# A change to a kernel

A Trainium2 kernel in raw Bass. Each change is traced through the code before it is run; then its result is given, and at the end why.

## The inputs

From the reference program:

~~~python
D_MODEL = 1024
BATCH = 1
SEQ = 256
DEPTH = 2
HEAD_DIM = 64
N_ATTN_HEADS = 8
N_SGU_GROUPS = 8
ATTN_WIDTH = N_ATTN_HEADS * HEAD_DIM
SGU_WIDTH = N_SGU_GROUPS * HEAD_DIM
MIX_WIDTH = ATTN_WIDTH + SGU_WIDTH
IN_COLS = 3 * ATTN_WIDTH + N_ATTN_HEADS + 2 * SGU_WIDTH
Q_BLOCK = 128
CHUNK = 128
D_FF_DENSE = 2816
N_EXPERTS = 8
TOP_K = 2
D_FF_EXPERT = 3584
N_MOD = 6
EPS = 1e-6
N_DENSE = (DEPTH + 1) // 2
N_MOE = DEPTH // 2
kernel_name = "hybrid_fox_sgu_moe_block"
_drawn_inputs = setup_inputs
def setup_inputs(seed: int = 0) -> dict:
    key = jax.random.key(seed)
    ks = jax.random.split(key, 24)
    f32 = jnp.float32
    D = D_MODEL
    def nrm(k, shape, scale):
        return jax.random.normal(k, shape, f32) * scale
    def gain(k, shape):
        return 1.0 + 0.02 * jax.random.normal(k, shape, f32)
    return {
        "x": jax.random.normal(ks[0], (BATCH, SEQ, D), f32),
        "c": jax.random.normal(ks[1], (BATCH, D), f32),
        "w_ada": nrm(ks[2], (DEPTH, D, N_MOD * D), 0.1 * D ** -0.5),
        "b_ada": nrm(ks[3], (DEPTH, N_MOD * D), 0.01),
        "g_pre_mix": gain(ks[4], (DEPTH, D)),
        "g_post_mix": gain(ks[5], (DEPTH, D)),
        "g_pre_ffn": gain(ks[6], (DEPTH, D)),
        "g_post_ffn": gain(ks[7], (DEPTH, D)),
        "w_in": nrm(ks[8], (DEPTH, D, IN_COLS), D ** -0.5),
        "b_forget": jax.random.uniform(ks[9], (DEPTH, N_ATTN_HEADS), f32, 1.0, 5.0),
        "g_v": gain(ks[10], (DEPTH, SGU_WIDTH)),
        "w_spatial": nrm(ks[11], (DEPTH, N_SGU_GROUPS, CHUNK, CHUNK), 0.5 * CHUNK ** -0.5),
        "b_spatial": 1.0 + nrm(ks[12], (DEPTH, N_SGU_GROUPS, CHUNK), 0.1),
        "g_out_attn": gain(ks[13], (DEPTH, ATTN_WIDTH)),
        "g_out_sgu": gain(ks[14], (DEPTH, SGU_WIDTH)),
        "w_out": nrm(ks[15], (DEPTH, MIX_WIDTH, D), MIX_WIDTH ** -0.5),
        "w_gate_up_dense": nrm(ks[16], (N_DENSE, D, 2 * D_FF_DENSE), D ** -0.5),
        "w_down_dense": nrm(ks[17], (N_DENSE, D_FF_DENSE, D), D_FF_DENSE ** -0.5),
        "w_router": nrm(ks[18], (N_MOE, D, N_EXPERTS), D ** -0.5),
        "w_gate_up_exp": nrm(ks[19], (N_MOE, N_EXPERTS, D, 2 * D_FF_EXPERT), D ** -0.5),
        "w_down_exp": nrm(ks[20], (N_MOE, N_EXPERTS, D_FF_EXPERT, D), D_FF_EXPERT ** -0.5),
    }
def setup_inputs(seed=0):
    import zlib
    import numpy as np
    out = dict(_drawn_inputs(seed))
    spreads = {}
    factors = {'g_v': 2.96}
    for name, (base, spread) in spreads.items():
        noise = np.random.default_rng([zlib.crc32(name.encode()), seed]).standard_normal(out[name].shape)
        drawn = base * np.exp(spread * noise) if base else spread * noise
        out[name] = __import__('jax').numpy.asarray(drawn.astype(out[name].dtype))
    for name, factor in factors.items():
        out[name] = (out[name] * factor).astype(out[name].dtype)
    return out
~~~

## The kernel

This version passes the check below. Parts that the changes do not touch are left out, as marked.

~~~python
from contextlib import ExitStack
import concourse.bass as bass
from concourse import mybir
F32 = mybir.dt.float32
F32R = mybir.dt.float32r
BF16 = mybir.dt.bfloat16
I32 = mybir.dt.int32
ALU = mybir.AluOpType
ACT = mybir.ActivationFunctionType
AX_X = mybir.AxisListType.X
P = 128
RAW = 6
# ... lines 13 to 28 left out
def hybrid_fox_sgu_moe(nc, x, c, w_ada, b_ada, g_pre_mix, g_post_mix, g_pre_ffn, g_post_ffn,
                       w_in, b_forget, g_v, w_spatial, b_spatial, g_out_attn, g_out_sgu, w_out,
                       w_gate_up_dense, w_down_dense, w_router, w_gate_up_exp, w_down_exp, out):
    _, T, D = x.shape
    DEPTH = w_ada.shape[0]
# ... lines 34 to 38 left out
    E = w_router.shape[2]
    FE = w_down_exp.shape[2]
    KC = D // P
    NT = T // P
    AC = AW // P
    HALF = 512
    TPC = HALF // P
    DT = FD // P
    ET = FE // P
    SE = FE // HALF
    SD = -(-DT // TPC)
    QSCALE = float(DH) ** -0.5
    assert KC * HALF == 2 * PIECE and DEPTH == 2 and T == 2 * P and D == 1024 and FE % HALF == 0
    def dense_tiles(s):
        return min(TPC, DT - s * TPC)
# ... lines 54 to 92 left out
    with ctx:
        def sb(name, shape, dt=F32):
            return ctx.enter_context(nc.sbuf_tensor(name, shape, dt))
        def sem(name):
            return ctx.enter_context(nc.semaphore(name))
# ... lines 98 to 104 left out
        x_sb = sb("x_sb", [P, NT, D])
        row = sb("row", [P, 2, D])
# ... lines 107 to 111 left out
        vec = sb("vec", [P, 2, P])
# ... lines 113 to 115 left out
        w_r = sb("w_r", [P, KC, E])
        b_f = sb("b_f", [P, H])
        c_act = sb("c_act", [P, KC])
        NR = 7
        ss = sb("ss", [P, DEPTH * NR, NT])
        ms = sb("ms", [P, DEPTH * NR, NT])
        rstd = sb("rstd", [P, DEPTH * NR, NT])
# ... lines 123 to 131 left out
        lg = sb("lg", [P, NT, E])
        lmax = sb("lmax", [P, NT])
        rank = sb("rank", [P, NT, E])
        sel = sb("sel", [P, NT, E])
        gate = sb("gate", [P, NT, E + 1])
        gden = sb("gden", [P, NT])
        posm = sb("posm", [P, NT, E + 1])
        wide = sb("wide", [1, E], I32)
# ... lines 140 to 161 left out
        hT = at(16, 8).rearrange("p (k t) -> p k t", k=KC)
# ... lines 163 to 173 left out
        before = at(53.5, 0.25).rearrange("p (a b) -> p a b", a=E)
        cmp1 = at(54, 0.5).rearrange("p (i a b) -> p i a b", i=NT, a=E)
        cmp2 = at(54.5, 0.5).rearrange("p (i a b) -> p i a b", i=NT, a=E)
        tmp_e = at(16, 8).rearrange("p (i d) -> p i d", i=NT)
        ps = ctx.enter_context(nc.psum_tensor("ps", [P, 8, 512], F32))
        def bank(b, n=1):
            return ps[:, b:b + n, :].rearrange("p b n -> p (b n)")
# ... lines 181 to 184 left out
        hTf_act = sem("hTf_act")
        hTf_dve = sem("hTf_dve")
# ... lines 187 to 198 left out
        small_landed = sem("small_landed")
# ... lines 200 to 208 left out
        vec_ready = sem("vec_ready")
        c_ready = sem("c_ready")
        ada_out = sem("ada_out")
        ada_done = sem("ada_done")
# ... lines 213 to 215 left out
        ss_ready = sem("ss_ready")
# ... lines 217 to 220 left out
        x_new = sem("x_new")
# ... lines 222 to 241 left out
        s_ready = sem("s_ready")
        pv_ps = sem("pv_ps")
        attn_raw = sem("attn_raw")
        attn_ready = sem("attn_ready")
        mix_ps = sem("mix_ps")
# ... lines 247 to 253 stand in the diff
        htok_act = sem("htok_act")
        htok_dve = sem("htok_dve")
        logit_ps = sem("logit_ps")
        lmax_ready = sem("lmax_ready")
        gexp_ready = sem("gexp_ready")
# ... lines 259 to 270 left out
        yacc_done = sem("yacc_done")
        NORM_MIX, SV, ATTN, SGU, POST_MIX, NORM_FFN, POST_FFN = range(NR)
        rows0, r0 = {}, 0
        for name, ap, n in (("c", c, KC), ("g_pre_mix", g_pre_mix, DEPTH * KC), ("g_pre_ffn", g_pre_ffn, DEPTH * KC),
# ... lines 275 to 279 left out
        NB = DEPTH * 6 * KC
        assert R0 <= P and NB <= P
        def col(name, layer, k, n=1):
            at0 = rows0[name][1] + layer * (rows0[name][2] // DEPTH) + k
            return vec[:, 0, at0:at0 + n]
        def b_ada_col(layer, kind, k, n):
            at0 = (layer * 6 + kind) * KC + k
            return vec[:, 1, at0:at0 + n]
        def raw3(slot, w=HALF):
            return raw[:, slot, :].rearrange("p (k n) -> p k n", n=HALF)[:, :, 0:w]
        def shaped(t, slot, key):
            if key[-3] == "down":
                return t[:, slot, :].rearrange("p (k n) -> p k n", n=D)
            w = P * dense_tiles(key[2]) if key[0] == "ffn" else HALF
# ... lines 294 to 298 left out
        def write_hi(act, key):
# ... lines 300 to 303 left out
            act.activation(shaped(w_hi, m % STAGED, key), shaped(raw, slot, key), ACT.Copy).then_inc(hi_ready, 1)
# ... lines 305 to 315 left out
        def products_done(eng, key):
            m, part = staged_index(key)
            eng.wait_ge(used, m + 1 + part)
# ... lines 319 to 322 left out
        ACT_BANKS = (0, 2)
        DVE_BANKS = (1, 3)
# ... lines 325 to 335 left out
        def _(sp):
            in_col = {"q": 0, "k": AW, "v": 2 * AW, "u": 3 * AW + H, "s": 4 * AW + H}
            def source(key):
# ... lines 339 to 351 left out
                if kind == "down":
                    return w_down_dense[0, a + h * 2 * P:a + (h + 1) * 2 * P, :]
                w = P * dense_tiles(s)
# ... lines 355 to 359 left out
            for n, key in enumerate(stream):
                if n == 2:
                    sp.dma_start(x_sb[:, :, :], x[0].rearrange("(i p) d -> p i d", p=P)).then_inc(x_landed, 16)
# ... lines 363 to 366 left out
            with sp.Fori(0, E) as e:
                for j, (kind, s, h) in enumerate(expert_order):
                    n = N0 + j
                    sp.wait_ge(raw_used, n - RAW + 1 + e * PE_)
                    if kind == "down":
# ... lines 372 to 376 left out
                    sp.dma_start(shaped(raw, n % RAW, ("exp", e, kind, s, h)),
                                 src.rearrange("a (k p) n -> p (a k) n", p=P)).then_inc(landed[n % RAW], 16)
            for i in range(NT):
                sp.wait_ge(x_new, NT * 3 + i + 1)
                sp.dma_start(out[0, i * P:(i + 1) * P, :], x_sb[:, i, :]).then_inc(out_stored, 16)
# ... lines 382 to 388 stand in the diff
            def load_row(which, layer):
                src = (g_post_mix, g_post_ffn)[which]
                act.dma_start(row[:, which, :], src[layer:layer + 1, :].to_broadcast([P, D])).then_inc(row_landed[which], 16)
            def load_seed(n):
                _, layer, kind, half = gate_order[n]
                a = kind * D + half * HALF
                act.dma_start(ada_seed[0:1, n % 2, :], b_ada[layer:layer + 1, a:a + HALF]).then_inc(seed_landed[n % 2], 16)
# ... lines 396 to 410 stand in the diff
                    kw = {} if bias is None else {"bias": bias}
                    if 2 * request + i:
                        act.wait_ge(ss_ready, 2 * request + i)
                    act.activation(junk[:, 0:src.shape[1]], src, ACT.Square, accum_out=ss[:, request, i:i + 1], **kw).then_inc(ss_ready, 1)
                return one
            done = [0]
            def advance(key):
                while done[0] <= staged_at[key]:
                    write_hi(act, staged_keys[done[0]])
                    done[0] += 1
            def input_squares(n, layer, ffn):
                sq = squares(lambda i: (x_sb[:, i, :], None))
                for i in range(NT):
                    if n == 0:
                        act.wait_ge(x_landed, 16)
                    else:
# ... lines 427 to 445 stand in the diff
                return lambda kc: (col("g_out_attn", layer, kc) if kc < AC else col("g_out_sgu", layer, kc - AC), None)
            def silu(step, B, w, key):
                products_done(act, key)
                act.wait_ge(act_ready, step)
                for b in range(B):
                    a = act.activation(sil[:, b, 0:w], bank(2 * b)[:, 0:w], ACT.Silu)
                a.then_inc(sil_ready, 1)
            def act_hi(step, B, w, tbank, c0=0):
                act.wait_ge(T_ps, step + 1)
                for b in range(B):
                    a = act.activation(actT_hi[:, 0:w // P, c0 + b * P:c0 + (b + 1) * P], bank(tbank(b))[:, 0:w].rearrange("p (t n) -> p t n", n=P), ACT.Copy)
                a.then_inc(actT_hi_ready, 1)
# ... lines 458 to 466 stand in the diff
                    src = bank(4 + m).rearrange("p (a t) -> p a t", a=2)
                    for r in range(2):
                        a = act.activation(qz[64 * r:64 * r + 64, 4 * m + r:4 * m + r + 3:2, :], src[64 * r:64 * r + 64], ACT.Copy, scale=QSCALE)
                a.then_inc(qk_ready, 1)
                advance(("in", L, "v", 1))
                products_done(act, ("in", L, "k", 1))
                act.activation(kT, bank(6, 2).rearrange("p (a t) -> p a t", a=AC), ACT.Copy).then_inc(k_ready, 1)
# ... lines 474 to 476 left out
                act.activation(fz[:, 3, :], fz[:, 3, :], ACT.Ln, bias=1.0).then_inc(lnz_ready, 1)
                advance(("in", L, "s", 0))
                for qb, S in enumerate((S0, S1)):
                    act.wait_ge(max_ready, 2 * L + qb + 1)
                    for h in range(H):
                        a = act.activation(S[:, h, :], S[:, h, :], ACT.Exp, bias=nmax[:, qb, h:h + 1], accum_out=psums[:, qb, h:h + 1])
                    a.then_inc(exp_ready, 1)
                    if qb == 0:
                        advance(("in", L, "s", 1))
                products_done(act, ("in", L, "u", 1))
                for i in range(NT):
                    act.activation(u_sb[:, i, :], bank(6 + i), ACT.Gelu_apprx_tanh).then_inc(gelu_ready, 1)
                products_done(act, ("in", L, "s", 1))
                for i in range(NT):
                    act.activation(s_sb[:, i, :], bank(4 + i), ACT.Gelu_apprx_tanh, accum_out=ssum[:, i:i + 1]).then_inc(gelu_ready, 1)
                for n in range(0, 6, 2):
                    act.wait_ge(PT_ps, 6 * L + n + 1)
                    b = (0, 1, 2, 3, 6, 7)[n]
                    act.activation(PT[:, 4 * n:4 * n + 4, :], bank(b).rearrange("p (a t) -> p a t", t=P), ACT.Copy).then_inc(PT_act, 1)
                act.wait_ge(mean_ready, L + 1)
                sq = squares(lambda i: (s_sb[:, i, :], nmean[:, i:i + 1]))
                for i in range(NT):
                    sq(i, L * NR + SV)
                advance(("out", L, 0, 0))
                sq = squares(lambda i: (attn[:, i, :], None))
                for i in range(NT):
                    act.wait_ge(attn_raw, 2 * L + i + 1)
                    sq(i, L * NR + ATTN)
                sq = squares(lambda i: (sgu[:, i, :], None))
                for i in range(NT):
                    act.wait_ge(sgu_raw, 2 * L + i + 1)
                    sq(i, L * NR + SGU)
                input_parts(3 * L + 1, branch_gain(L), (mT_ps, 4 * L))
                advance(("out", L, 1, 1))
                if L == 0:
                    load_forget(1)
# ... lines 513 to 520 stand in the diff
                act.wait_ge(ada_done, 10 if L == 0 else len(ada_order))
                input_parts(3 * L + 2, modulation(L, 1), (xT_ready, 8 * L + 4))
                if L == 0:
                    load_row(0, 1)
                    load_seed(2)
                    load_seed(3)
                    order = ffn_order(SD, lambda s: dense_tiles(s) // 2)
                    for j, (kind, s, h) in enumerate(order):
                        advance(("ffn", kind, s, h))
                        for kind, s, h in ((order[j - STAGED + 1],) if j >= STAGED - 1 else ()) if j < len(order) - 1 else order[j - STAGED + 1:]:
                            w = P * dense_tiles(s)
                            if kind == "up" and h == 1:
                                silu(s, NT, w, ("ffn", "up", s, 1))
                                if s == 0:
                                    act_hi(s, NT, w, lambda b: 2 * b + 1)
                            if kind == "down" and h == dense_tiles(s) // 2 - 1 and s < SD - 1:
                                act_hi(s + 1, NT, P * dense_tiles(s + 1), lambda b: 2 * b + 1)
                                if s == 0:
# ... lines 539 to 548 stand in the diff
                    load_seed(6)
                    load_seed(7)
            act.wait_ge(htok_ps, 1)
            act.activation(htok[:, 0, :], bank(0, 2), ACT.Copy).then_inc(htok_act, 1)
            act.wait_ge(lmax_ready, 1)
            for i in range(NT):
                a = act.activation(gate[:, i, 0:E], lg[:, i, :], ACT.Exp, bias=lmax[:, i:i + 1])
            a.then_inc(gexp_ready, 1)
            def gathered(e, first):
                act.wait_ge(gath_ps, e + 1)
                for b in range(2):
                    act.activation(slots(hT_hi, b, 0), bank(first + b).rearrange("p (k t) -> p k t", t=P), ACT.Copy).then_inc(hT_hi_ready, 1)
            def expert(e, B, last):
                order, step0 = expert_order, SD + e * SE
                if B == 2:
                    act.wait_ge(second_ps, e + 1)
                    for b in range(2):
                        a = act.activation(slots(hT_hi, b, 1), bank(2 + b).rearrange("p (k t) -> p k t", t=P), ACT.Copy)
# ... lines 567 to 569 left out
                for j, (kind, s, h) in enumerate(order):
                    if j >= AHEAD:
                        write_hi(act, ("exp", e, kind, s, h))
                    for kind, s, h in ((order[j - STAGED + 1],) if j >= STAGED - 1 else ()) if j < PE_ - 1 else order[j - STAGED + 1:]:
# ... lines 574 to 581 left out
                        if kind == "down" and s < SE - 1 and h == B - 1:
# ... lines 583 to 585 left out
                products_done(act, ("exp", e, "down", SE - 1, 1))
                for b in range(B):
                    a = act.activation(ye[:, b, 0:HALF], bank(4 + 2 * b), ACT.Copy)
# ... lines 589 to 604 left out
            with act.Fori(0, E - 1) as e:
                routed(e, False)
            routed(E - 1, True)
            for i in range(NT):
                act.wait_ge(yacc_done, NT * E + i + 1)
                squares(lambda i: (yacc[:, i, :], None))(i, NR + POST_FFN)
        @block.gpsimd
        def _(pool):
            links = [0]
            def link(ins):
                links[0] += 1
                ins.then_inc(pool_seq, 1)
                pool.wait_ge(pool_seq, links[0])
# ... lines 618 to 620 left out
            link(nc.gpsimd.memset(ada_seed[:, :, :], 0.0))
# ... lines 622 to 627 left out
            link(nc.gpsimd.memset(neg_pick, 0.0))
            nc.gpsimd.affine_select(out=neg_pick, in_=neg_pick, compare_op=ALU.not_equal, fill=-1.0, base=0,
                                    pattern=[[-1, H], [0, P]], channel_multiplier=1).then_inc(consts, 1)
            def inverse(request):
                pool.wait_ge(ms_ready, request + 1)
                nc.gpsimd.tensor_tensor(rstd[:, request, :], ms[:, request, :], neg_half[:, :], ALU.pow).then_inc(rstd_ready, 1)
            for L in range(DEPTH):
# ... lines 635 to 640 left out
                inverse(L * NR + NORM_MIX)
# ... lines 642 to 646 left out
                for request in (SV, ATTN, SGU, POST_MIX, NORM_FFN):
                    inverse(L * NR + request)
                if L == 0:
                    inverse(POST_FFN)
            nc.gpsimd.iota(iota, pattern=[[1, T]], base=0, channel_multiplier=0, allow_small_or_imprecise_dtypes=True)
            nc.gpsimd.affine_select(out=tri_strict, in_=ones[:, :], compare_op=ALU.is_gt, fill=0.0, base=0,
                                    pattern=[[1, P]], channel_multiplier=-1)
            nc.gpsimd.affine_select(out=before, in_=ones[:, 0:E * E].rearrange("p (a b) -> p a b", a=E), compare_op=ALU.is_gt,
                                    fill=0.0, base=0, pattern=[[1, E], [-1, E]], channel_multiplier=0).then_inc(moe_consts, 1)
            inverse(NR + POST_FFN)
        @block.vector
        def _(dve):
            links = [0]
            def link(ins):
                links[0] += 1
                ins.then_inc(dve_seq, 1)
                dve.wait_ge(dve_seq, links[0])
            V = nc.vector
            dve.wait_ge(vecT, 1)
            V.tensor_copy(vec[:, 0, 0:R0], bank(0)[:, 0:R0])
            V.tensor_copy(vec[:, 1, 0:NB], bank(0)[:, P:P + NB]).then_inc(vec_ready, 1)
            def ada_sum(key):
                n = ada_order.index(key[:4])
                h = key[4]
                if n == 0 and h == 0:
                    dve.wait_ge(c_ready, 1)
# ... lines 673 to 676 left out
                for k in range(KC // 2):
                    kc = h * KC // 2 + k
                    if kc == 0 and key[:4] in gate_order:
                        m = gate_order.index(key[:4])
                        dve.wait_ge(seed_landed[m % 2], 16 * (m // 2 + 1))
                        ins = V.scalar_tensor_tensor(acc, w[:, k, :], c_act[:, 0:1], ada_seed[:, m % 2, :], ALU.mult, ALU.add)
                    elif kc == 0:
                        ins = V.tensor_scalar(acc, w[:, k, :], c_act[:, 0:1], None, ALU.mult)
                    else:
                        ins = V.scalar_tensor_tensor(acc, w[:, k, :], c_act[:, kc:kc + 1], acc, ALU.mult, ALU.add)
                    if k < KC // 2 - 1:
                        link(ins)
# ... lines 689 to 691 left out
            finished = [0]
            def finish(n):
                while finished[0] < n:
                    ada_finish(finished[0])
                    finished[0] += 1
            def advance(*key):
                while done[0] <= raw_at[key]:
                    k = stream[done[0]]
                    if k[0] == "ada":
                        n = ada_order.index(k[:4])
                        if k[4] == 0:
                            finish(n if k[:4] in dense_ada and n % 2 == 0 else n - 1)
                        ada_sum(k)
                    else:
                        write_lo(dve, k)
                    done[0] += 1
            def ada_finish(n):
# ... lines 709 to 711 left out
                ffn = int(name.endswith("ffn"))
                ks = half * 4
                src = bank(ada_bank(n))
                if name.startswith("gate"):
                    dve.wait_ge(row_landed[ffn], 16 * (layer + 1))
                    r = row[:, ffn, half * HALF:(half + 1) * HALF]
                    V.scalar_tensor_tensor(r, src, 1.0, r, ALU.add, ALU.mult).then_inc(ada_done, 1)
                elif name.startswith("shift"):
                    V.tensor_tensor(mod[:, layer, 2 * ffn, ks:ks + 4], src[:, 0:4], b_ada_col(layer, kind, ks, 4), ALU.add).then_inc(ada_done, 1)
                else:
                    dve.wait_ge(ada_done, n)
                    link(V.tensor_tensor(modt[:, :], src[:, 0:4], b_ada_col(layer, kind, ks, 4), ALU.add))
                    V.scalar_tensor_tensor(mod[:, layer, 2 * ffn + 1, ks:ks + 4], modt[:, :], 1.0,
                                           col("g_pre_ffn" if ffn else "g_pre_mix", layer, ks, 4), ALU.add, ALU.mult).then_inc(ada_done, 1)
            def mean_square(request, width):
                dve.wait_ge(ss_ready, 2 * (request + 1))
                V.tensor_scalar(ms[:, request, :], ss[:, request, :], 1.0 / width, EPS, ALU.mult, ALU.add).then_inc(ms_ready, 1)
            def scaled_input(n, layer, ffn):
                request = layer * NR + (NORM_FFN if ffn else NORM_MIX)
                mean_square(request, D)
                dve.wait_ge(rstd_ready, request + 1)
# ... lines 733 to 747 stand in the diff
            def modulation(layer, ffn):
                return lambda kc: (mod[:, layer, 2 * ffn + 1, kc:kc + 1], mod[:, layer, 2 * ffn, kc:kc + 1])
            def branch_gain(layer):
                return lambda kc: (col("g_out_attn", layer, kc) if kc < AC else col("g_out_sgu", layer, kc - AC), None)
            def gated(step, B, w):
                dve.wait_ge(sil_ready, step + 1)
                for b in range(B):
                    l = V.tensor_tensor(act_t[:, b, 0:w], sil[:, b, 0:w], bank(2 * b + 1)[:, 0:w], ALU.mult)
                l.then_inc(act_ready, 1)
            def act_lo(step, B, w, tbank, c0=0):
                dve.wait_ge(actT_hi_ready, step + 1)
                for b in range(B):
                    l = V.tensor_tensor(actT_lo[:, 0:w // P, c0 + b * P:c0 + (b + 1) * P], bank(tbank(b))[:, 0:w].rearrange("p (t n) -> p t n", n=P),
# ... lines 761 to 784 stand in the diff
                dve.wait_ge(f_ps, L + 1)
                dve.wait_ge(small_landed, 16 * (3 + 2 * L))
                link(V.tensor_tensor(fz[:, 0, :].rearrange("p (i h) -> p i h", i=NT), bank(0)[:, 0:NT * H].rearrange("p (i h) -> p i h", i=NT),
                                     b_f[:, :].unsqueeze(1).to_broadcast([P, NT, H]), ALU.add))
                V.tensor_scalar(fz[:, 2, :], fz[:, 0, :], 0.0, None, ALU.min)
                V.scalar_tensor_tensor(fz[:, 1, :], fz[:, 0, :], -1.0, fz[:, 0, :], ALU.mult, ALU.min).then_inc(z_ready, 1)
                finish(mixer_chunks[1] + 1)
                advance("in", L, "v", 1)
# ... lines 793 to 796 left out
                V.tensor_copy(LT[0:H, :], bank(1)[0:H, 0:T])
                V.tensor_copy(Lq[:, :, :].rearrange("p i h -> p (i h)"), bank(1)[:, T:T + NT * H]).then_inc(L_ready, 1)
                advance("in", L, "u", 0)
                products_done(dve, ("in", L, "v", 1))
                for i in range(NT):
                    V.tensor_copy(v_sb[:, i, :], bank(2 + i)).then_inc(v_ready, 1)
                advance("in", L, "s", 0)
                dve.wait_ge(L_ready, L + 1)
                dve.wait_ge(score_ps, 2 * L + 1)
                V.tensor_tensor(S0, bank(4, 2).rearrange("p (h k) -> p h k", h=H), Lq[:, 0, :].unsqueeze(2).to_broadcast([P, H, P]), ALU.add).then_inc(score_sb, 1)
                dve.wait_ge(score_ps, 2 * L + 2)
                V.tensor_tensor(S1, bank(0, 4).rearrange("p (h k) -> p h k", h=H), Lq[:, 1, :].unsqueeze(2).to_broadcast([P, H, T]), ALU.add).then_inc(score_sb, 1)
# ... lines 809 to 811 left out
                advance("in", L, "s", 1)
                finish(mixer_chunks[-1] + 1)
                dve.wait_ge(exp_ready, 2 * L + 2)
                link(V.reciprocal(rsums[:, :, :], psums[:, :, :]))
# ... lines 816 to 820 left out
                V.tensor_scalar(nmean[:, :], ssum[:, :], -1.0 / AW, None, ALU.mult).then_inc(mean_ready, 1)
                mean_square(L * NR + SV, AW)
                dve.wait_ge(rstd_ready, L * NR + SV + 1)
                dve.wait_ge(g_v_landed, 16 * (L + 1))
                for i in range(NT):
                    link(V.tensor_scalar(s_sb[:, i, :], s_sb[:, i, :], nmean[:, i:i + 1], rstd[:, L * NR + SV, i:i + 1], ALU.add, ALU.mult))
                    V.tensor_tensor(s_sb[:, i, :], s_sb[:, i, :], g_v_sb, ALU.mult).then_inc(s_ready, 1)
                for i in range(NT):
                    dve.wait_ge(pv_ps, 2 * L + i + 1)
                    V.tensor_tensor(attn[:, i, :].rearrange("p (h d) -> p h d", h=H), bank(4 + i).rearrange("p (h d) -> p h d", h=H),
                                    rsums[:, i, :].unsqueeze(2).to_broadcast([P, H, DH]), ALU.mult).then_inc(attn_raw, 1)
                for i in range(NT):
                    dve.wait_ge(mix_ps, 2 * L + i + 1)
                    link(V.tensor_tensor(sgu[:, i, :].rearrange("p (g d) -> p g d", g=G), bank(6 + i).rearrange("p (g d) -> p g d", g=G),
                                         col("b_spatial", L, 0, G).unsqueeze(2).to_broadcast([P, G, DH]), ALU.add))
                    V.tensor_tensor(sgu[:, i, :], sgu[:, i, :], u_sb[:, i, :], ALU.mult).then_inc(sgu_raw, 1)
                mean_square(L * NR + ATTN, AW)
                advance("out", L, 0, 0)
                dve.wait_ge(rstd_ready, L * NR + ATTN + 1)
                for i in range(NT):
                    V.tensor_scalar(attn[:, i, :], attn[:, i, :], rstd[:, L * NR + ATTN, i:i + 1], None, ALU.mult).then_inc(attn_ready, 1)
                mean_square(L * NR + SGU, AW)
                dve.wait_ge(rstd_ready, L * NR + SGU + 1)
# ... lines 844 to 860 stand in the diff
                        advance("ffn", kind, s, h)
                        for kind, s, h in ((order[j - STAGED + 1],) if j >= STAGED - 1 else ()) if j < len(order) - 1 else order[j - STAGED + 1:]:
                            w = P * dense_tiles(s)
                            if kind == "up" and h == 1:
                                gated(s, NT, w)
                                if s == 0:
                                    act_lo(s, NT, w, lambda b: 2 * b + 1)
                            if kind == "down" and h == 0 and s < SD - 1:
                                finish(10 + 2 * (s + 2))
                            if kind == "down" and h == dense_tiles(s) // 2 - 1 and s < SD - 1:
# ... lines 871 to 876 stand in the diff
            dve.wait_ge(logit_ps, 1)
            link(V.tensor_copy(lg[:, :, :].rearrange("p i e -> p (i e)"), bank(4)[:, 0:NT * E]))
            V.tensor_reduce(lmax[:, :], lg[:, :, :], AX_X, ALU.max, negate=True).then_inc(lmax_ready, 1)
            other = lg[:, :, :].unsqueeze(2).to_broadcast([P, NT, E, E])
            own = lg[:, :, :].unsqueeze(3).to_broadcast([P, NT, E, E])
            V.tensor_tensor(cmp1, other, own, ALU.is_gt)
            link(V.tensor_tensor(cmp2, other, own, ALU.is_equal))
            dve.wait_ge(moe_consts, 1)
            for i in range(NT):
                l = V.tensor_tensor(cmp2[:, i], cmp2[:, i], before, ALU.mult)
            link(l)
            link(V.tensor_tensor(cmp1, cmp1, cmp2, ALU.add))
            link(V.tensor_reduce(rank[:, :, :], cmp1, AX_X, ALU.add))
# ... lines 890 to 892 left out
            link(V.tensor_tensor(gate[:, :, 0:E], gate[:, :, 0:E], sel[:, :, :], ALU.mult))
            link(V.tensor_reduce(gden[:, :], gate[:, :, 0:E], AX_X, ALU.add))
            link(V.reciprocal(gden[:, :], gden[:, :]))
            for i in range(NT):
                V.tensor_scalar(gate[:, i, 0:E], gate[:, i, 0:E], gden[:, i:i + 1], None, ALU.mult)
            dve.wait_ge(pos_ps, 1)
            V.memset(posm[:, :, E:E + 1], -1.0)
            V.memset(gate[:, :, E:E + 1], 0.0)
            link(V.scalar_tensor_tensor(posm[:, :, 0:E], bank(4)[:, 0:NT * E].rearrange("p (i e) -> p i e", i=NT), 1.0, sel[:, :, :], ALU.add, ALU.mult))
            V.tensor_scalar(posm[:, :, 0:E], posm[:, :, 0:E], -1.0, None, ALU.add)
            V.tensor_scalar(wide[:, :], bank(4)[0:1, NT * E:NT * E + E], float(P), None, ALU.is_gt).then_inc(route_ready, 1)
            for i in range(NT):
                V.memset(yacc[:, i, :], 0.0).then_inc(yacc_done, 1)
            def pick_slots(dst, e, gated_, ready):
                for i in range(NT):
                    if gated_:
                        l = V.tensor_scalar(dst[:, i, :], iota, posm[:, i, bass.ds(e, 1)], gate[:, i, bass.ds(e, 1)], ALU.is_equal, ALU.mult)
# ... lines 910 to 917 left out
            def expert(e, B, last):
                order, step0 = expert_order, SD + e * SE
# ... lines 920 to 927 left out
                for j, (kind, s, h) in enumerate(order):
# ... lines 929 to 936 left out
                    for kind, s, h in ((order[j - STAGED + 1],) if j >= STAGED - 1 else ()) if j < PE_ - 1 else order[j - STAGED + 1:]:
# ... lines 938 to 945 left out
                        if kind == "down" and s < SE - 1 and h == B - 1:
# ... lines 947 to 949 left out
                products_done(dve, ("exp", e, "down", SE - 1, 1))
# ... lines 951 to 958 left out
                for i in range(NT):
                    dve.wait_ge(scat_ps, e * NT + i + 1)
                    dve.wait_ge(yacc_done, e * NT + i + 1)
                    V.tensor_tensor(yacc[:, i, :], yacc[:, i, :], bank((6, 4)[i], 2), ALU.add).then_inc(yacc_done, 1)
# ... lines 963 to 968 left out
            dve.wait_ge(route_ready, 1)
            pick_slots(pick, 0, False, pick_ready)
            gathered_lo(0, 6)
            for key in expert_order[:AHEAD]:
                write_lo(dve, ("exp", 0) + key)
# ... lines 974 to 979 stand in the diff
            mm = nc.tensor.matmul
            pe.wait_ge(consts, 1)
            pe.wait_ge(vec_landed, 16 * (len(rows0) + 1))
            for a, n in enumerate((R0, NB)):
                l = nc.tensor.transpose(bank(0)[:, a * P:a * P + n], vec_raw[0:n, a, :], ident[0:n, 0:n])
            l.then_inc(vecT, 1)
            nada = [0]
            def ada_reduce():
# ... lines 988 to 990 left out
                if n >= 2:
                    pe.wait_ge(ada_done, n - 1)
# ... lines 993 to 1000 left out
            def input_transposed(n):
                for kc in range(KC):
                    for i in range(NT):
                        if kc == 0:
                            pe.wait_ge(xn_ready, NT * n + i + 1)
                        l = nc.tensor.transpose(bank(kc // 2)[:, (kc % 2) * T + i * P:(kc % 2) * T + (i + 1) * P],
                                                xn[:, i, kc * P:(kc + 1) * P], ident[:, :])
                    if kc % 2:
                        l.then_inc(xT_ready, 1)
            def input_ready(n, b=3):
                pe.wait_ge(hT_lo_ready, 4 * n + b + 1)
            def product(dst, stationary, moving, first, last, start=None):
                s_hi, s_lo = stationary
                m_hi, m_lo = moving
                start = first if start is None else start
# ... lines 1016 to 1020 left out
            def moving_weights(key, dst_of, B, ready=None):
                h = key[-1]
                hi, lo = staged(pe, key)
                for k in range(KC // 2):
                    kc = h * KC // 2 + k
                    if ready is not None and k % 2 == 0:
                        pe.wait_ge(hT_lo_ready, ready(kc))
                    for b in range(B):
                        l = product(dst_of(b), tokens(kc, b), (hi[:, k, :], lo[:, k, :]), kc == 0, kc == KC - 1)
                l.then_inc(used, 1)
            def ffn_piece(key, B, s_first, s_last, ready=None, w=HALF):
                kind, s, h = key[-3:]
                if kind == "down":
# ... lines 1034 to 1048 left out
                for b in range(B):
                    for t in range(tiles):
                        l = nc.tensor.transpose(bank(tbank(b))[:, t * P:(t + 1) * P], act_t[:, b, t * P:(t + 1) * P], ident[:, :])
                l.then_inc(T_ps, 1)
            for L in range(DEPTH):
# ... lines 1054 to 1066 stand in the diff
                for j, name in enumerate("qk"):
                    for h in range(2):
                        hi, lo = staged(pe, ("in", L, name, h))
                        for k in range(KC // 2):
                            kc = h * KC // 2 + k
                            if j == 0 and k % 2 == 0:
                                input_ready(3 * L, kc // 2)
                            if j == 1 and kc == 0:
                                pe.wait_ge(wT_ready, 2 * L + 2)
                            for m in range(AC):
                                cols = slice(m * P, (m + 1) * P)
                                l = product(bank(4 + 2 * j + m // 2)[:, (m % 2) * T:(m % 2 + 1) * T], (hi[:, k, cols], lo[:, k, cols]),
                                            (hT_hi[:, kc, :], hT_lo[:, kc, :]), kc == 0, kc == KC - 1, start=(kc == 0 and m % 2 == 0))
# ... lines 1080 to 1082 left out
                pe.wait_ge(small_landed, 16 * (3 + 2 * L))
                for i in range(NT):
                    for k in range(KC):
                        l = mm(bank(0)[:, i * H:(i + 1) * H], hT[:, k, i * P:(i + 1) * P], w_f[:, k, :], start=(k == 0), stop=(k == KC - 1))
# ... lines 1087 to 1090 left out
                pe.wait_ge(ada_done, nada[0] - 1)
                project("v", 2)
                pe.wait_ge(logf_ready, L + 1)
                pe.wait_ge(ada_done, nada[0])
                dst = bank(1)[0:H, 0:P]
                mm(dst, logf[:, 0, :], tri[:, :], start=True, stop=True)
                dst = bank(1)[0:H, P:T]
                mm(dst, logf[:, 0, :], ones[:, :], start=True, stop=False)
                mm(dst, logf[:, 1, :], tri[:, :], start=False, stop=True)
                mm(bank(1)[:, T:T + H], tri[:, :], logf[:, 0, :], start=True, stop=True)
                mm(bank(1)[:, T + H:T + 2 * H], ones[:, :], logf[:, 0, :], start=True, stop=False)
                mm(bank(1)[:, T + H:T + 2 * H], tri[:, :], logf[:, 1, :], start=False, stop=True).then_inc(L_ps, 1)
# ... lines 1103 to 1105 left out
                for qb in range(NT):
# ... lines 1107 to 1109 left out
                    for h in range(H):
                        dst = bank(4, 2)[:, h * P:(h + 1) * P] if qb == 0 else bank(0, 4)[:, h * T:(h + 1) * T]
# ... lines 1112 to 1122 left out
                pe.wait_ge(ada_done, nada[0])
# ... lines 1124 to 1146 left out
                for branch, (src, ready) in enumerate(((attn, attn_ready), (sgu, sgu_ready))):
                    pe.wait_ge(ready, 2 * (L + 1))
                    for kc in range(AC):
                        for i in range(NT):
                            l = nc.tensor.transpose(bank(2 * branch + kc // 2)[:, (kc % 2) * T + i * P:(kc % 2) * T + (i + 1) * P],
                                                    src[:, i, kc * P:(kc + 1) * P], ident[:, :])
                        if kc % 2:
                            l.then_inc(mT_ps, 1)
                for half in range(2):
                    for h in range(2):
                        moving_weights(("out", L, half, h), lambda b: bank(4 + 2 * b + half), NT, (lambda kc: 4 * (3 * L + 1) + kc // 2 + 1) if half == 0 else None)
                        if L == 0 and half != h:
                            ada_reduce()
                if L == 0:
                    pe.wait_ge(ada_done, nada[0])
                input_transposed(2 * L + 1)
                if L == 0:
                    pe.wait_ge(x_new, NT)
                    for kind, s, h in ffn_order(SD, lambda s: dense_tiles(s) // 2):
                        tiles = dense_tiles(s)
                        if kind == "down" and h == 0:
# ... lines 1168 to 1170 left out
                        if s and kind == "gate" and h == 0:
                            pe.wait_ge(sil_ready, s)
                            pe.wait_ge(ada_done, nada[0])
                        if s and kind == "up" and h == 0:
                            pe.wait_ge(actT_lo_ready, s)
                            pe.wait_ge(ada_done, nada[0])
                        ffn_piece(("ffn", kind, s, h), NT, s == 0, lambda tt: s == SD - 1 and tt == tiles - 1, w=tiles * P)
                        if s == 0 and kind == "up" and h == 1:
                            act_transposed(0, NT, tiles, lambda b: 2 * b + 1)
                        if kind == "down" and h == tiles // 2 - 1 and s < SD - 1:
                            act_transposed(s + 1, NT, dense_tiles(s + 1), lambda b: 2 * b + 1)
# ... lines 1182 to 1185 left out
                        if kind == "down" and h == 0 and s < SD - 1:
# ... lines 1187 to 1190 left out
            pe.wait_ge(hTf_act, 12)
            pe.wait_ge(hTf_dve, 12)
            for i in range(NT):
                for k in range(KC):
                    l = nc.tensor.transpose(bank(2 * i, 2)[:, k * P:(k + 1) * P], hT[:, k, i * P:(i + 1) * P], ident[:, :])
                l.then_inc(htok_ps, 1)
            pe.wait_ge(x_new, NT * 3)
# ... lines 1198 to 1207 left out
            mm(bank(4)[:, 2 * E:3 * E], ones[:, :], sel[:, 1, :], start=False, stop=True).then_inc(pos_ps, 1)
# ... lines 1209 to 1217 left out
            def expert(e, B):
# ... lines 1219 to 1226 left out
                for kind, s, h in expert_order:
# ... lines 1228 to 1242 left out
                    if s == 0 and h == 1 and kind == ("gate" if B == 2 else "up"):
                        pe.wait_ge(pickg_ready, e + 1)
                        pe.wait_ge(yacc_done, (e + 1) * NT)
# ... lines 1246 to 1291 left out
~~~

## The check

Each version is built for the chip and then run in the instruction-level simulator with its race detector on. The run must end, and the outputs must be finite and agree with the reference within bounds. A version can fail by a data race, a semaphore race, a deadlock, NaN or inf, wrong values, a read of memory that it has not written, or a refusal by the build. The simulator fills memory that was never written with NaN and refuses most reads of bytes that still belong to an earlier tile.

## Change 1, to the kernel above

~~~diff
--- before.py
+++ after.py
@@ -247,7 +247,7 @@
         sgu_raw = sem("sgu_raw")
         sgu_ready = sem("sgu_ready")
         mT_ps = sem("mT_ps")
-        y_ps = sem("y_ps")
+        y_row = sem("y_row")
         sil_ready = sem("sil_ready")
         act_ready = sem("act_ready")
         htok_ps = sem("htok_ps")
@@ -382,7 +382,6 @@
             sp.wait_ge(out_stored, 16 * NT)
         @block.scalar
         def _(act):
-            act.dma_start(w_r[:, :, :], w_router[0].rearrange("(k p) e -> p k e", p=P)).then_inc(small_landed, 16)
             def load_forget(layer):
                 act.dma_start(w_f[:, :, :], w_in[layer, :, 3 * AW:3 * AW + H].rearrange("(k p) e -> p k e", p=P)).then_inc(small_landed, 16)
                 act.dma_start(b_f[:, :], b_forget[layer:layer + 1, :].to_broadcast([P, H])).then_inc(small_landed, 16)
@@ -396,15 +395,16 @@
             def load_spatial(layer):
                 act.dma_start(wsp_raw, w_spatial[layer].rearrange("g t s -> t g s")).then_inc(wsp_landed, 16)
                 act.dma_start(g_v_sb, g_v[layer:layer + 1, :].to_broadcast([P, AW])).then_inc(g_v_landed, 16)
+            act.wait_ge(vec_ready, 1)
+            act.activation(c_act[:, :], vec[:, 0, 0:KC], ACT.Silu).then_inc(c_ready, 1)
+            act.dma_start(w_r[:, :, :], w_router[0].rearrange("(k p) e -> p k e", p=P)).then_inc(small_landed, 16)
+            load_spatial(0)
             load_forget(0)
-            load_spatial(0)
             load_row(0, 0)
             load_row(1, 0)
             act.wait_ge(seed_zero, 1)
             load_seed(0)
             load_seed(1)
-            act.wait_ge(vec_ready, 1)
-            act.activation(c_act[:, :], vec[:, 0, 0:KC], ACT.Silu).then_inc(c_ready, 1)
             def squares(src_of):
                 def one(i, request):
                     src, bias = src_of(i)
@@ -427,19 +427,23 @@
                         act.wait_ge(x_new, NT * (n - 1) + i + 1)
                     sq(i, layer * NR + (NORM_FFN if ffn else NORM_MIX))
             def input_parts(n, scale_bias, ps_ready):
-                for b in ACT_BANKS:
-                    act.wait_ge(ps_ready[0], ps_ready[1] + b + 1)
-                    for kc in (2 * b, 2 * b + 1):
-                        scale, bias = scale_bias(kc)
-                        a = act.activation(hT[:, kc, :], bank(b)[:, (kc % 2) * T:(kc % 2 + 1) * T],
-                                           ACT.Identity if bias is not None else ACT.Copy, scale=scale, **({} if bias is None else {"bias": bias}))
-                    a.then_inc(hTf_act, 1)
                 for b in range(4):
                     if b in ACT_BANKS:
+                        act.wait_ge(ps_ready[0], ps_ready[1] + b + 1)
+                        for kc in (2 * b, 2 * b + 1):
+                            scale, bias = scale_bias(kc)
+                            a = act.activation(hT[:, kc, :], bank(b)[:, (kc % 2) * T:(kc % 2 + 1) * T],
+                                               ACT.Identity if bias is not None else ACT.Copy, scale=scale, **({} if bias is None else {"bias": bias}))
+                        a.then_inc(hTf_act, 1)
                         act.wait_ge(hTf_act, 2 * n + b // 2 + 1)
                     else:
                         act.wait_ge(hTf_dve, 2 * n + b // 2 + 1)
                     act.activation(hT_hi[:, 2 * b:2 * b + 2, :], hT[:, 2 * b:2 * b + 2, :], ACT.Copy).then_inc(hT_hi_ready, 1)
+            def post_squares(n, request):
+                for i in range(NT):
+                    if i:
+                        act.wait_ge(y_row, NT * n + 1)
+                    squares(lambda i: (bank(4 + 2 * i, 2), None))(i, request)
             def modulation(layer, ffn):
                 return lambda kc: (mod[:, layer, 2 * ffn + 1, kc:kc + 1], mod[:, layer, 2 * ffn, kc:kc + 1])
             def branch_gain(layer):
@@ -458,9 +462,9 @@
             for layer in range(DEPTH):
                 L = layer
                 input_squares(2 * L, L, 0)
+                advance(("in", L, "k", 0))
                 act.wait_ge(ada_done, 4 if L == 0 else len(ada_order) - 2)
                 input_parts(3 * L, modulation(L, 0), (xT_ready, 8 * L))
-                advance(("in", L, "k", 0))
                 act.wait_ge(zeros, L + 1)
                 products_done(act, ("in", L, "q", 1))
                 for m in range(2):
@@ -513,8 +517,7 @@
                     load_spatial(1)
                     advance(("ffn", "gate", 0, 1))
                 products_done(act, ("out", L, 1, 1))
-                for i in range(NT):
-                    squares(lambda i: (bank(4 + 2 * i, 2), None))(i, L * NR + POST_MIX)
+                post_squares(2 * L, L * NR + POST_MIX)
                 if L == 0:
                     advance(("ffn", "up", 0, 0))
                 input_squares(2 * L + 1, L, 1)
@@ -539,10 +542,9 @@
                                     act.wait_ge(ada_done, 12)
                                     load_seed(4)
                                     load_seed(5)
+                    advance(("in", 1, "q", 1))
                     products_done(act, ("ffn", "down", SD - 1, 0))
-                    for i in range(NT):
-                        squares(lambda i: (bank(4 + 2 * i, 2), None))(i, POST_FFN)
-                    advance(("in", 1, "q", 1))
+                    post_squares(1, POST_FFN)
                     act.wait_ge(x_new, NT * 2)
                     load_row(1, 1)
                     act.wait_ge(ada_done, 18)
@@ -733,15 +735,14 @@
                 for i in range(NT):
                     V.tensor_scalar(xn[:, i, :], x_sb[:, i, :], rstd[:, request, i:i + 1], None, ALU.mult).then_inc(xn_ready, 1)
             def input_parts(n, scale_bias, ps_ready):
-                for b in DVE_BANKS:
-                    dve.wait_ge(ps_ready[0], ps_ready[1] + b + 1)
-                    for kc in (2 * b, 2 * b + 1):
-                        scale, bias = scale_bias(kc)
-                        l = V.tensor_scalar(hT[:, kc, :], bank(b)[:, (kc % 2) * T:(kc % 2 + 1) * T], scale, bias, ALU.mult,
-                                            *(() if bias is None else (ALU.add,)))
-                    l.then_inc(hTf_dve, 1)
-            def input_lo(n):
                 for b in range(4):
+                    if b in ACT_BANKS:
+                        dve.wait_ge(ps_ready[0], ps_ready[1] + b + 2)
+                        for kc in (2 * b + 2, 2 * b + 3):
+                            scale, bias = scale_bias(kc)
+                            l = V.tensor_scalar(hT[:, kc, :], bank(b + 1)[:, (kc % 2) * T:(kc % 2 + 1) * T], scale, bias, ALU.mult,
+                                                *(() if bias is None else (ALU.add,)))
+                        l.then_inc(hTf_dve, 1)
                     dve.wait_ge(hT_hi_ready, 4 * n + b + 1)
                     V.tensor_tensor(hT_lo[:, 2 * b:2 * b + 2, :], hT[:, 2 * b:2 * b + 2, :], hT_hi[:, 2 * b:2 * b + 2, :].bitcast(F32),
                                     ALU.subtract).then_inc(hT_lo_ready, 1)
@@ -761,24 +762,29 @@
                                         actT_hi[:, 0:w // P, c0 + b * P:c0 + (b + 1) * P].bitcast(F32), ALU.subtract)
                 l.then_inc(actT_lo_ready, 1)
             def post(request, which, ys, tmp_, n):
+                dve.wait_ge(ada_done, finished[0])
+                for i in reversed(range(NT)):
+                    if i == 0:
+                        dve.wait_ge(ss_ready, 2 * request + 1)
+                    V.tensor_tensor(tmp_[:, i, :], ys[i], row[:, which, :], ALU.mult).then_inc(y_row, 1)
                 mean_square(request, D)
                 dve.wait_ge(rstd_ready, request + 1)
-                for i in range(NT):
-                    link(V.scalar_tensor_tensor(tmp_[:, i, :], ys[i], rstd[:, request, i:i + 1], row[:, which, :], ALU.mult, ALU.mult))
-                    V.tensor_tensor(x_sb[:, i, :], x_sb[:, i, :], tmp_[:, i, :], ALU.add).then_inc(x_new, 1)
+                dve.wait_ge(y_row, NT * (n + 1))
+                for i in range(NT):
+                    V.scalar_tensor_tensor(x_sb[:, i, :], tmp_[:, i, :], rstd[:, request, i:i + 1], x_sb[:, i, :], ALU.mult, ALU.add).then_inc(x_new, 1)
             for L in range(DEPTH):
                 if L == 0:
                     advance(*ada(0, "shift_mix")[1], 0)
                 scaled_input(2 * L, L, 0)
                 if L == 0:
                     advance(*ada(0, "scale_mix")[1], 1)
+                    advance("in", 0, "q", 0)
                     finish(4)
                 dve.wait_ge(ada_done, 4 if L == 0 else len(ada_order) - 2)
                 input_parts(3 * L, modulation(L, 0), (xT_ready, 8 * L))
                 for n in range(2):
                     dve.wait_ge(wT_ps, 2 * L + n + 1)
                     V.tensor_copy(wT[:, 4 * n:4 * n + 4, :], bank(6 + n).rearrange("p (a t) -> p a t", t=P)).then_inc(wT_ready, 1)
-                input_lo(3 * L)
                 advance("in", L, "v", 0)
                 mixer_chunks = [ada_order.index(k) for k in mixer_ada[L].values()]
                 finish(mixer_chunks[0] + 1)
@@ -844,17 +850,16 @@
                 for i in range(NT):
                     V.tensor_scalar(sgu[:, i, :], sgu[:, i, :], rstd[:, L * NR + SGU, i:i + 1], None, ALU.mult).then_inc(sgu_ready, 1)
                 input_parts(3 * L + 1, branch_gain(L), (mT_ps, 4 * L))
-                input_lo(3 * L + 1)
                 advance("out", L, 1, 1)
                 if L == 0:
                     finish(10)
                     advance("ffn", "gate", 0, 1)
+                products_done(dve, ("out", L, 1, 1))
                 post(L * NR + POST_MIX, 0, [bank(4 + 2 * i, 2) for i in range(NT)], tmp, 2 * L)
                 scaled_input(2 * L + 1, L, 1)
                 if L == 1:
                     dve.wait_ge(ada_done, len(ada_order))
                 input_parts(3 * L + 2, modulation(L, 1), (xT_ready, 8 * L + 4))
-                input_lo(3 * L + 2)
                 if L == 0:
                     order = ffn_order(SD, lambda s: dense_tiles(s) // 2)
                     for j, (kind, s, h) in enumerate(order):
@@ -871,6 +876,7 @@
                                 act_lo(s + 1, NT, P * dense_tiles(s + 1), lambda b: 2 * b + 1)
                     finish(22)
                     advance("in", 1, "q", 1)
+                    products_done(dve, ("ffn", "down", SD - 1, dense_tiles(SD - 1) // 2 - 1))
                     post(POST_FFN, 1, [bank(4 + 2 * i, 2) for i in range(NT)], tmp, 1)
             dve.wait_ge(htok_ps, 2)
             V.tensor_copy(htok[:, 1, :], bank(2, 2)).then_inc(htok_dve, 1)
@@ -974,6 +980,7 @@
             with dve.Fori(0, E - 1) as e:
                 routed(e, False)
             routed(E - 1, True)
+            dve.wait_ge(yacc_done, NT * (E + 1))
             post(NR + POST_FFN, 1, [yacc[:, i, :] for i in range(NT)], tmp_e, 3)
         @block.tensor
         def _(pe):
@@ -1054,13 +1061,13 @@
                 if L:
                     pe.wait_ge(x_new, NT * 2)
                     pe.wait_ge(ada_done, nada[0])
+                pe.wait_ge(vec_ready, 1)
+                input_transposed(2 * L)
                 pe.wait_ge(wsp_masked, L + 1)
                 for g in range(G):
                     l = nc.tensor.transpose(bank(6 + g // 4)[:, (g % 4) * P:(g % 4 + 1) * P], wsp_raw[:, g, :], ident[:, :])
                     if g % 4 == 3:
                         l.then_inc(wT_ps, 1)
-                pe.wait_ge(vec_ready, 1)
-                input_transposed(2 * L)
                 if L == 0:
                     for _ in range(4):
                         ada_reduce()
~~~

### Trace

1. The hunks in order.
- `y_ps` becomes `y_row`.
- The `w_r` DMA leaves the head of the scalar block. `c_act` moves to that head behind `vec_ready`, and `load_spatial(0)` precedes `load_forget(0)`.
- Scalar `input_parts` becomes one loop over `b` (banks 0 and 2, `hT`, `hT_hi`, `hTf_act`). `post_squares` is new.
- Scalar `advance(("in", L, "k", 0))` moves before `input_parts`.
- Both post squares go through `post_squares`, and `("in", 1, "q", 1)` is advanced earlier.
- Vector `input_parts` absorbs `input_lo`.
- `post` multiplies by `row` first, then folds in `rstd` and `x_sb`.
- Vector advances `("in", 0, "q", 0)` earlier, and the `wT` copies now follow the lo parts.
- Vector gains two `products_done` waits and `yacc_done` at `NT * (E + 1)`.
- PE runs `input_transposed(2 * L)` before the `wsp_raw` transposes.

2. Start-up: can `act.wait_ge(vec_ready, 1)` at the head cause a cycle? `vec_ready` comes from vector after `vecT`. PE gives `vecT` after `consts` and `vec_landed`. The printed scalar head held no `vec_raw` DMA before the change, so scalar does not feed it. `consts` is pool's, ahead of its layer loop. `small_landed` still collects three DMAs in layer 0, and the printed waits ask 16*3 = 48, the full sum, so their order is free. Layer 1 asks 80, which is five DMAs. `g_v_landed` and `wsp_landed` keep their counts. No cycle shows.

3. Interleaved `input_parts`, n = 0.
- Scalar b=0 waits xT 1, writes kc 0,1, waits `hTf_act` 1 and incs `hT_hi_ready` to 1.
- Vector b=0 waits xT 2, writes kc 2,3 from bank 1, incs `hTf_dve` to 1, waits hi 1 and writes lo 0.
- Scalar b=1 waits `hTf_dve` 1. Scalar b=2 waits xT 3 and `hTf_act` 2.
- Vector b=1 waits hi 2. Vector b=2 waits xT 4, writes kc 6,7 from bank 3, then waits hi 3. b=3 waits hi 4.
- Scalar b=3 waits `hTf_dve` 2, which vector gave at its b=2 before any wait on hi 3.
The chain is acyclic. For n = 5 the counts are 11 and 12 for `hTf_*`, and PE's `hTf_act, 12` still matches.

4. The lo write is now earlier: could it hit a source that PE is still transposing? Vector used to reach lo only after ready count 4. Now lo 0 follows count 2, while PE may still read `xn` or `sgu`. This hurts only if `hT_lo` or `hT_hi` shares bytes with those. Their declarations are left out, so no sharing is shown. Earlier readers of `hT_lo` are matmuls older in PE's program than these transposes, and the Trainium skill (TensorE page) has matmuls complete in program order.

5. Scalar's early `k,0`: does staging it need PE to have used `q,0`? PE cannot use `q,0` until `input_ready`, so two staging slots would deadlock. `STAGED` is left out. In the passing code scalar does `advance(("ffn", "up", 0, 0))` before `input_parts(3 * L + 2, ...)`, while PE needs that input for `gate` 0,0. If `ffn_order` starts gate 0, gate 1, up 0, that is also three pieces staged without input. Hence at least three slots, and `q,0`, `q,1`, `k,0` fit.

6. Raw slots: `k,0` must land without vector passing `input_parts`. `RAW` is 6. Vector has advanced through `q,0`, or `q,1` in layer 1. One mixer chunk, two pieces, appears finished by `v,0`, so `k,0` lies at most about four places behind `q,0`, inside six. Vector's `write_lo` of `q,0` may wait on `hi_ready`. In layer 0 scalar gives that after `input_squares`, before its `ada_done` wait and `input_parts`. `finish(4)` needs PE's reductions, which sit behind `input_transposed` (fed by `scaled_input`, already issued) and `wsp_masked` (pool, from a DMA issued at start). This closes.

7. PE order: `wsp_raw` is now read after `xT_ready`. Could writes to `hT` clobber it? `load_spatial(1)` is issued in layer 0 before `input_parts(3 * L + 2, ...)` writes `hT`, `hT_hi` and `hT_lo`, and its data must survive to layer 1. So `wsp_raw` shares with none of them. Banks: `input_transposed` writes 0 to 3. In layer 0 `vec_ready` frees bank 0. In layer 1 `xn_ready` follows post 1, after all readers. Banks 6 and 7 are covered by `x_new, NT * 2`. The k products still wait `wT_ready, 2 * L + 2`, and vector's copies now also need scalar's hi parts.

8. `post`, n = 0, request 4, with PSUM banks. Vector i=1 reads banks 6,7 after `products_done`. Scalar squares i=0 read banks 4,5. These are different banks. Vector i=0 waits `ss_ready` 9, scalar's i=0. Scalar i=1 waits `y_row` 1, which is vector's i=1, since `reversed` runs it first. For n = 1, request 6: `y_row` 3 and `ss_ready` 13. For n = 2, request 11: `y_row` 5 and `ss_ready` 23. Each threshold meets only the intended increment. The Trainium skill (PSUM page) counts even two readers in one bank and quadrant as a collision, and these waits separate them.

9. Last key: DT = 22, TPC = 4, SD = 6, `dense_tiles(5)` = 2, so h = 0. Vector's wait names the same piece as scalar's. Scalar's earlier `("in", 1, "q", 1)` needs slots freed by ffn pieces whose activations were already issued in the loop tail.

10. Is `row` ready? `dve.wait_ge(ada_done, finished[0])` covers every in-place gate write: 10, 22, then the later total. `load_row(1, 1)` follows `x_new, 4`, and each `x_new` follows `y_row, NT * (n + 1)`, so the row reads are done.

11. Values and operands: tmp = y·row, then tmp·rstd + x. This equals the old formula. tmp is read only after `y_row` 2, 4, 6, 8. There is one PSUM input at most, and the outputs are fp32 SBUF. The following squares wait `x_new`, so `scaled_input` is ordered.

12. Early tmp write: it now overlaps scalar's squares, which write `junk`. If `tmp` or `tmp_e` shared bytes with `junk`, that would race. The declarations of `tmp` and `junk` are left out. PE's readers are finished by `products_done`, or for post 3 by `yacc_done` 18 behind `scat_ps`. Final scalar waits are 17 and 18, with total NT*(E+1) = 18, and vector and scalar only both read `yacc`.

13. Weighing: no printed line leads to a failure. The riskiest new access is vector reading PSUM y beside scalar's squares, closed by `act.wait_ge(y_row, NT * n + 1)` and `dve.wait_ge(ss_ready, 2 * request + 1)`. What remains is unseen overlap of `hT_lo` or `tmp` in the arena, and the unseen `STAGED`. The forecast is a pass.

Verdict before the run: it passes the check (chance of passing: 80 in 100).

### Result

The version passed the check.

## Why change 1 passed

A near version deadlocked:

~~~text
DeadlockException: Deadlock detected!
simulate(): machine quiescent with 11 timeline(s) still parked — deadlock:
  Core 0: DVE waits for ACT, ACT waits for DVE.
  The program has branches, so an instruction said to be still to come may never run.
  Core 0: DVE is stuck at I-2983 (TensorTensor, kernel.py:309): hi_ready (Sem107) is 49 and must be >= 50. ACT I-964 (Activation, kernel.py:304) would add 1, but comes 3 instructions after I-960, where ACT is stuck; 178 more instructions would add to it.
[cut]
~~~

From that version to this one:

~~~diff
--- before.py
+++ after.py
@@ -543,7 +543,7 @@
                                     load_seed(4)
                                     load_seed(5)
+                    advance(("in", 1, "q", 1))
                     products_done(act, ("ffn", "down", SD - 1, 0))
                     post_squares(1, POST_FFN)
-                    advance(("in", 1, "q", 1))
                     act.wait_ge(x_new, NT * 2)
                     load_row(1, 1)
~~~

The easiest place to break is the end of the dense FFN, where this change makes ACT and DVE depend on each other in both directions. In `post_squares(1, POST_FFN)`, ACT at i = 1 waits `y_row` >= NT * 1 + 1 = 3. Only DVE's `post(POST_FFN, 1, ...)` can give that third increment, since the first post gives two. Before that post, DVE runs `advance("in", 1, "q", 1)`, whose lo writes wait on `hi_ready` from ACT's `write_hi`.

The line that keeps this right is ACT's `advance(("in", 1, "q", 1))`, now ahead of `post_squares`, so the hi parts do not lie behind the `y_row` wait.

The near version has that line after `post_squares`. Its message shows the cycle: DVE's TensorTensor needs `hi_ready` 50 and has 49. ACT I-964 would add it, but comes 3 instructions after I-960, where ACT is stuck. I-960 is likely the second square, held by `y_row`; the message does not name that semaphore. The rule comes from the code and the message: each engine runs its waits in program order.

The first post has the safe order already: ACT and DVE both advance `("ffn", "gate", 0, 1)` before the squares and the post. The former kernel could keep ACT's advance last because its squares did not wait for DVE's post.

The trace in hindsight. Step 8 counted the new waits correctly: `y_row` 3 with `ss_ready` 13 for post 1. It did not ask what DVE must finish before giving `y_row` 3. Step 9 looked at the moved `("in", 1, "q", 1)` only for slots "freed by ffn pieces", so the `hi_ready` and `y_row` cycle that the move prevents was never traced. The pass was therefore forecast without closing its main deadlock risk.

Steps 4 and 12 rested on left-out arena declarations, step 5 on the unseen `STAGED` and a supposed `ffn_order`, and step 6 on a supposed stream order. The passing run settles these doubts for the simulator: no race or deadlock arose from them. It settles nothing for the chip.

To carry over. When a change adds a wait from one engine to another inside a phase where the second already waits for the first, list what each engine must still issue before its increment, and check that every staged write the other needs stands ahead of the new wait.
